# A change to a kernel

A Trainium2 kernel in Tile. Each change is traced through the code before it is run; then its result is given, and at the end why.

## The inputs

From the reference program:

~~~python
D_MODEL = 1024
BATCH = 1
SEQ = 256
DEPTH = 2
GRID_W = 64
CTX_LEN = 256
EPS = 1e-6
ROPE_BASE = 10000.0
ATTN_BLOCK = 128
A_HEADS = 4
A_DK = 128
A_DV = 128
A_WIDTH = A_HEADS * A_DK
HGRN_CHUNK = 16
B_HEADS = 4
B_HALF = 64
B_DV = 2 * B_HALF
B_WIDTH = B_HEADS * B_DV
EVEN_IN = 5 * A_WIDTH + 3 * B_WIDTH
C_HEADS = 16
C_KV_HEADS = 4
C_HEAD_DIM = 64
C_WINDOW = 128
ODD_IN = (C_HEADS + 2 * C_KV_HEADS) * C_HEAD_DIM
N_EXPERTS = 16
N_GROUPS = 4
EXPERTS_PER_GROUP = N_EXPERTS // N_GROUPS
TOP_K = 2
D_EXPERT = 1024
MOE_BLOCK = 128
N_EVEN = (DEPTH + 1) // 2
N_ODD = DEPTH // 2
F32 = jnp.float32
DEPTH_2 = 1
D_MIX = D_MODEL
ATTN_HEADS = 4
QK_NOPE_DIM = 128
QK_ROPE_DIM = 64
QK_HEAD_DIM = QK_NOPE_DIM + QK_ROPE_DIM
V_HEAD_DIM = 128
ATTN_WIDTH = ATTN_HEADS * V_HEAD_DIM
Q_LORA_RANK = 256
KV_LORA_RANK = 128
ROPE_THETA = 10000.0
Q_BLOCK = 128
LRU_WIDTH = D_MIX - ATTN_WIDTH
LRU_HEADS = 4
LRU_BLOCK = LRU_WIDTH // LRU_HEADS
CONV_WIDTH = 4
LRU_C = 8.0
D_FF_EXPERT = 256
def setup_inputs(seed=0):
    out = dict(first_inputs(seed))
    for name, value in second_inputs(seed + 1).items():
        if name != "x":
            out[name + "_2"] = value
    return out
def setup_inputs(seed=0):
    import zlib
    import numpy as np
    out = dict(_drawn_inputs(seed))
    spreads = {}
    factors = {'norm_mix_g': 2.769,
     'hgrn_lb_logits': 8.0,
     'hgrn_onorm_g': 4.229,
     'diff_subln_g': 3.317,
     'swa_sink': 64.0,
     'norm1_g_2': 3.122,
     'q_a_norm_2': 7.214,
     'kv_a_norm_2': 3.458,
     'q_norm_2': 8.0,
     'k_norm_2': 8.0,
     'lru_ba_2': 27.114,
     'lru_bx_2': 8.0,
     'attn_out_norm_2': 14.962,
     'lru_out_norm_2': 15.319,
     'b_router_group_2': 18.319,
     'b_router_expert_2': 27.913,
     'conv_b_2': 2.985,
     'norm2_g_2': 5.454}
    for name, (base, spread) in spreads.items():
        noise = np.random.default_rng([zlib.crc32(name.encode()), seed]).standard_normal(out[name].shape)
        drawn = base * np.exp(spread * noise) if base else spread * noise
        out[name] = __import__('jax').numpy.asarray(drawn.astype(out[name].dtype))
    for name, factor in factors.items():
        out[name] = (out[name] * factor).astype(out[name].dtype)
    return out
~~~

## The kernel

This version passes the check below. Parts that the changes do not touch are left out, as marked.

~~~python
import itertools
from contextlib import ExitStack
import numpy as np
import concourse.bass as bass
from concourse import mybir
from concourse.ap import AP
F32 = mybir.dt.float32
F32R = mybir.dt.float32r
BF16 = mybir.dt.bfloat16
I32 = mybir.dt.int32
U8 = mybir.dt.uint8
AF = mybir.ActivationFunctionType
# ... lines 13 to 16 left out
P = 128
D = 1024
KT = 8
# ... lines 20 to 29 left out
V_AB = 160
NVEC = 119, 176
NVR = 3
C_ID, C_TRI, C_SEL, C_GW, C_EW, C_TOK, C_E0 = 0, 128, 256, 258, 262, 294, 296
C_RK, C_LOW4, C_LOW8, C_ROW = 328, 344, 360, 424
NCST = 440
# ... lines 36 to 38 left out
PLAN = (96, 64, 96, 32) + (96, 64, 96, 64) + (96, 96, 64, 96) + (96, 64, 96, 64)
# ... lines 40 to 45 left out
def _consts():
# ... lines 47 to 58 left out
    half = 32
    inv = (1.0 / (np.float32(10000.0) ** (np.arange(0, half, 2, dtype=np.float32) / np.float32(half)))).astype(np.float32)
    ar = (t // 64).astype(np.float32)[:, None] * inv
    ac = (t % 64).astype(np.float32)[:, None] * inv
    ang = np.concatenate([ar, ar, ac, ac], -1).astype(np.float32)
    cs = np.cos(ang.astype(np.float64)).astype(np.float32).T
    sn = np.sin(ang.astype(np.float64)).astype(np.float32).T
# ... lines 66 to 84 left out
    for rank, i in enumerate(place):
        c[:, C_RK + i] = rank
        c[:, C_ROW + rank] = sum(PLAN[:i]) - sum(PLAN) % -P
    for col, n in ((C_LOW4, 4), (C_LOW8, 8)):
        c[:, col:col + n * n] = np.tri(n, n, -1).reshape(-1)
# ... lines 90 to 94 left out
    e[:, D_HM:D_HM + 1024] = m.reshape(P, 1024)
# ... lines 96 to 118 left out
        p, k, c = i
        h = KT // 2
        if isinstance(k, slice):
            return self.t[k.start // h][p, k.start % h:k.start % h + k.stop - k.start, c]
        return self.t[k // h][p, k % h, c]
class K:
    caps = (PLAN, 64, PLAN2)
    def __init__(self, tc, ins, out):
# ... lines 127 to 133 stand in the diff
    def t(self, pool, shape, tag, dt=F32, **kw):
        self.n += 1
        return pool.tile(list(shape), dt, name=f"{tag}_{self.n}", tag=tag, **kw)
    def pool(self, st, **kw):
        return st.enter_context(self.tc.tile_pool(**kw))
    def w2(self, pool, shape, dt=F32):
        return self.t(self.B or pool, shape, "w2", dt, bufs=self.nw2)
    def w4(self, pool, shape, dt=F32):
        return self.t(pool, shape, "w4", dt, bufs=self.nw4)
# ... lines 143 to 151 left out
    def setup(self, ctx, pages):
        tc, nc, I = self.tc, self.nc, self.I
        self.const = self.pool(ctx, name="const", bufs=1)
        self.pg = self.pool(ctx, name="pg", bufs=pages)
        self.npg = pages
        self.sm = self.pool(ctx, name="sm", bufs=4)
        cst = self.cst = self.const.tile([P, NCST], F32, name="cst")
        nc.sync.dma_start(out=cst, in_=I["cst"])
        self.idn = cst[:, C_ID:C_ID + P]
        self.late = self.pool(ctx, name="late", bufs=1, reuse_waits="tile")
        self.xs = Tokens([self.const.tile([P, 2, D], F32, name="xs"), self.t(self.late, [P, 2, D], "pg")])
        self.ones_b = self.const.tile([P, P], BF16, name="ones_b")
        nc.vector.memset(self.ones_b, 1.0)
        self.tri_b = self.const.tile([P, P], BF16, name="tri_b")
        nc.vector.tensor_copy(self.tri_b, cst[:, C_TRI:C_TRI + P])
        self.wn = 0
        self.nh = self.const.tile([P, 8], F32, name="nh")
        nc.vector.memset(self.nh, -0.5)
    def vectors(self, ps, vr):
        nc = self.nc
        nc.scalar.dma_start(out=vr, in_=self.I["vecs"].rearrange("(a p) n -> p a n", a=NVR))
        tp = self.t(ps, [P, NVR, P], "tp")
        for i in range(NVR):
            nc.tensor.transpose(tp[:, i, :], vr[:, i, :], self.idn)
        self.vc = self.const.tile([P, NVR * P], F32, name="vc")
        nc.vector.tensor_copy(self.vc, tp.rearrange("p a n -> p (a n)"))
        sg = self.t(self.sm, [P, 24], "sg", bufs=1)
        nc.scalar.activation(out=sg, in_=self.vc[:, 0:24], func=AF.Sigmoid)
        self.st = self.const.tile([P, 2, KT, 32], F32, name="st")
        nc.vector.memset(self.st, 0.0)
        for i, (s, j) in enumerate(((0, 0), (0, 1), (1, 0))):
            nc.vector.tensor_tensor(out=self.st[:, s, :, j], in0=self.vc[:, i * 8:(i + 1) * 8],
                                    in1=sg[:, i * 8:(i + 1) * 8], op=ALU.mult)
    def ada_chunk(self, ps, which, j, parts):
        nc, I = self.nc, self.I
        w = I["ada_w"][which] if which < 2 else I["w_ada_2"]
        s = 0 if which < 2 else 1
        wt = self.page(w[j])
        pa = self.t(ps, [P, 512], "ad", bufs=1) if which == 2 and j >= 4 else self.t(ps, [P, 512], "mm")
        for kk in range(2):
            for g in range(4):
# ... lines 193 to 199 stand in the diff
        self.rope = self.t(A, [P, 640], "rope", bufs=1)
        self.nc.sync.dma_start(out=self.rope, in_=self.I["cst2"][:, D_ROPE:D_ROPE + 640])
    def ada(self, ps, parts, which, vecs):
        nc = self.nc
        if which not in self.ac:
            self.ac[which] = self.const.tile([P, 6, KT, 2], F32, name=f"ac{which}")
        for v in vecs:
            for half in (range(2) if isinstance(v, int) else (v[1],)):
                v = v if isinstance(v, int) else v[0]
                pt = self.ada_chunk(ps, which, 2 * v + half, parts)
                pc = self.t(ps, [P, 4, P], "tp")
                for b in range(4):
                    nc.tensor.transpose(pc[:, b, :], pt[:, b * P:(b + 1) * P], self.idn)
                s = self.t(self.sm, [P, 4, 2], "ads")
                nc.vector.reduce_sum(out=s, in_=apx(pc, 0, [[P, 4], [1, 2], [32, 4]]), axis=AX.X)
# ... lines 215 to 220 stand in the diff
                                            in1=gcol.unsqueeze(2).to_broadcast([P, KT, 2]))
    def as_row(self, ps, tag, which, v, who, row):
        nc = self.nc
        for half in range(2):
            pr = self.t(ps, [P, 512], tag)
            for b in range(4):
                c = self.ac[which][:, v, half * 4 + b, who:who + 1]
                nc.tensor.matmul(out=pr[:, b * P:(b + 1) * P], lhsT=c.to_broadcast([P, P]), rhs=self.idn, start=True, stop=True)
            nc.scalar.copy(out=row[:, half * 512:(half + 1) * 512], in_=pr)
        return row
    def rstd(self, src, n, pool):
# ... lines 232 to 234 left out
        nc.scalar.activation(out=junk, in_=src, func=AF.Square, accum_out=ss)
# ... lines 236 to 243 left out
    def h_transposed(self, ps, pool, hT, tiles, acol, bcol, src=None):
        nc = self.nc
        for g0 in range(0, len(tiles), 2):
            who = tiles[g0][1]
            xn = []
            for ti, _ in tiles[g0:g0 + 2]:
                xi = self.xs[:, ti, :] if src is None else src[ti]
                r = self.rstd(xi, D, pool)
                x = self.w4(pool, [P, D])
                nc.vector.tensor_scalar(out=x, in0=xi, scalar1=r, scalar2=None, op0=ALU.mult)
                xn.append(x)
            self.transposed(ps, pool, hT, g0, who, xn, acol, bcol)
    def transposed(self, ps, pool, hT, g0, who, xn, acol, bcol):
        nc = self.nc
        for k2 in range(0, KT, 2):
            tp = self.t(ps, [P, 2, 2, P], "tp")
            for kk in range(2):
                for j in range(2):
                    nc.tensor.transpose(tp[:, kk, j, :], xn[j][:, (k2 + kk) * P:(k2 + kk + 1) * P], self.idn)
            f = self.w2(pool, [P, 2, 256])
            for kk in range(2):
                k = k2 + kk
                i = tp[:, kk].rearrange("p j t -> p (j t)")
                if kk:
                    nc.vector.tensor_scalar(out=f[:, kk, :], in0=i, scalar1=acol[:, k, who:who + 1],
                                            scalar2=bcol[:, k, who:who + 1], op0=ALU.mult, op1=ALU.add)
                else:
                    nc.scalar.activation(out=f[:, kk, :], in_=i, func=AF.Identity, scale=acol[:, k, who:who + 1],
                                         bias=bcol[:, k, who:who + 1])
            o = [x[:, k2:k2 + 2, g0 * P:(g0 + 2) * P] for x in hT]
            nc.scalar.copy(out=o[0], in_=f)
            nc.vector.tensor_tensor(out=o[1], in0=f, in1=o[0].bitcast(F32), op=ALU.subtract)
    def split(self, pool, w, tag, bufs, copy=None):
        nc = self.nc
        tags = [tag] * 2 if isinstance(tag, str) else tag
        bufs = [bufs] * 2 if isinstance(bufs, int) else bufs
        hi, lo = [], []
        for x, g, n in zip(w.t, tags, bufs):
# ... lines 282 to 284 left out
            for k in range(0, x.shape[1], m):
                (copy or nc.scalar.copy)(out=t[:, k:k + m], in_=x[:, k:k + m])
# ... lines 287 to 290 left out
    def proj_tok(self, ps, hT, t, w, c0, n):
        pm = self.t(ps, [P, n], "mm")
        ops = [(k, i, j) for k in range(KT) for i, j in ((0, 0), (0, 1), (1, 0))]
        for m, (k, i, j) in enumerate(ops):
# ... lines 295 to 297 left out
    def proj_feat(self, ps, hT, w, c0, t0, nt):
        pm = self.t(ps, [P, nt], "mm")
        ops = [(k, i, j) for k in range(KT) for i, j in ((0, 0), (0, 1), (1, 0))]
        for m, (k, i, j) in enumerate(ops):
# ... lines 302 to 304 left out
    def lower_bounds(self):
        nc, sm = self.nc, self.sm
        l = [self.vc[:, V_LB + 8 * i:V_LB + 8 * i + 8] for i in range(3)]
# ... lines 308 to 318 left out
        self.lb = self.const.tile([P, 8], F32, name="lb")
        self.olb = self.const.tile([P, 8], F32, name="olb")
        nc.vector.tensor_tensor(out=self.lb, in0=e[:, 0, :], in1=s, op=ALU.mult)
        nc.vector.tensor_scalar(out=self.olb, in0=self.lb, scalar1=-1.0, scalar2=1.0, op0=ALU.mult, op1=ALU.add)
    def head_norm(self, ps, A, o, gate, col, yT, slot):
        nc = self.nc
        sq = self.w2(A, [P, 4, P])
# ... lines 326 to 329 left out
        y = self.w2(A, [P, 4, P])
        nc.vector.tensor_tensor(out=y, in0=o, in1=r.unsqueeze(2).to_broadcast([P, 4, P]), op=ALU.mult)
        tp = self.t(ps, [P, 4, P], "tp")
        for n in range(4):
            nc.tensor.transpose(tp[:, n, :], y[:, n, :], self.idn)
        o = yT[:, slot, :]
        if gate is None:
            nc.scalar.activation(out=o, in_=tp.rearrange("p n t -> p (n t)"), func=AF.Copy, scale=col)
# ... lines 338 to 340 left out
    def hgrn_head(self, ps, A, hT, w, h, vt, yT):
        nc = self.nc
        pq = self.proj_feat(ps, hT, w, 0, 0, 512)
        sq = self.w2(A, [P, 512])
        nc.scalar.activation(out=sq, in_=pq, func=AF.Sigmoid)
        q = self.w2(A, [P, 512])
        nc.vector.scalar_tensor_tensor(out=q, in0=pq, scalar=float(P) ** -0.5, in1=sq, op0=ALU.mult, op1=ALU.mult)
        T = self.w4(A, [P, 2, 512])
        K2 = self.w4(A, [P, 2, 512])
        for d in range(2):
            pf = self.proj_feat(ps, hT, w, (1 + d) * P, 0, 512)
            sf = self.w2(A, [P, 512])
            nc.scalar.activation(out=sf, in_=pf, func=AF.Sigmoid)
            c = d * 4 + h
            nc.vector.tensor_scalar(out=T[:, 1 - d, :], in0=sf, scalar1=self.olb[:, c:c + 1], scalar2=self.lb[:, c:c + 1],
                                    op0=ALU.mult, op1=ALU.add)
            nc.scalar.activation(out=K2[:, d, :], in_=T[:, 1 - d, :], func=AF.Copy, scale=-1.0, bias=1.0)
        ks = self.w2(A, [P, 512])
        self.tt(ks, K2[:, 0, :], K2[:, 1, :], ALU.add)
        Q2 = self.w4(A, [P, 2, 512])
        nc.vector.tensor_tensor(out=Q2, in0=T, in1=q.unsqueeze(1).to_broadcast([P, 2, 512]), op=ALU.mult)
        yield
        pd = self.t(ps, [P, 4, P], "lv")
        for n in range(4):
            nc.tensor.matmul(out=pd[:, n, :], lhsT=ks[:, n * P:(n + 1) * P], rhs=q[:, n * P:(n + 1) * P], start=True, stop=True)
        Pm = self.w2(A, [P, 4, P])
        nc.scalar.copy(out=Pm, in_=pd)
        Tb = self.w4(A, [P, 1024])
        for l in range(7):
            b, nl = 1 << l, 512 >> l
            kc = self.w2(A, [P, 512])
            nc.scalar.copy(out=kc, in_=apx(K2, 0, [[2 * b, 256 >> l], [512 + b, 2], [1, b]]))
            pl = self.t(ps, [P, 4, P], "lv")
# ... lines 374 to 376 left out
            nc.vector.copy_predicated(out=Pm, mask=self.hm[:, l, :].unsqueeze(1).to_broadcast([P, 4, P]), data=pl)
            qv = apx(Q2, 0, [[512 + b, 2], [2 * b, nl // 2], [1, b]])
            nc.vector.tensor_tensor(out=qv, in0=qv, in1=apx(T, 1, [[nl - 1, 2], [2, nl // 2], [0, b]]), op=ALU.mult)
            for d in range(2):
                kv = apx(K2, d * (512 + b), [[2 * b, nl // 2], [1, b]])
                nc.vector.tensor_tensor(out=kv, in0=kv, in1=apx(T, (1 - d) * (nl + 1), [[2, nl // 2], [0, b]]), op=ALU.mult)
            Tn = Tb[:, 1024 - 2 * nl:1024 - nl].rearrange("p (d n) -> p d n", d=2)
            nc.vector.tensor_tensor(out=Tn, in0=apx(T, 0, [[nl, 2], [2, nl // 2]]), in1=apx(T, 1, [[nl, 2], [2, nl // 2]]), op=ALU.mult)
            T = Tn
# ... lines 386 to 419 left out
        self.head_norm(ps, A, po, sg, self.vc[:, V_ON:V_ON + 1], yT, h)
        yield
    def rope_t(self, ps, A, src, out):
        nc = self.nc
        pr = self.t(ps, [P, 256], "lv")
        nc.tensor.matmul(out=pr, lhsT=self.rope[:, 0:P], rhs=src, start=True, stop=True)
        a = self.w2(A, [P, 256])
        nc.vector.tensor_tensor(out=a, in0=pr, in1=self.rope[:, 384:640], op=ALU.mult)
        nc.vector.tensor_tensor(out=out, in0=src, in1=self.rope[:, 128:384], op=ALU.mult)
        nc.vector.tensor_tensor(out=out, in0=out, in1=a, op=ALU.add)
    def diff_lambda(self):
        nc, sm = self.nc, self.sm
        dl = self.t(sm, [P, 2, 2, 64], "dl", bufs=1)
        nc.sync.dma_start(out=dl.rearrange("p a b c -> p (a b c)"), in_=self.I["diff_lambda"].rearrange("o a b -> o (a b)").broadcast_to([P, 256]))
        pr = self.t(sm, [P, 2, 64], "dlp", bufs=1)
        nc.vector.tensor_tensor(out=pr, in0=dl[:, :, 0, :], in1=dl[:, :, 1, :], op=ALU.mult)
        s = self.t(sm, [P, 2], "dls", bufs=1)
        nc.vector.reduce_sum(out=s, in_=pr, axis=AX.X)
        nc.scalar.activation(out=s, in_=s, func=AF.Exp)
        self.lam = self.const.tile([P, 1], F32, name="lam")
        nc.vector.tensor_tensor(out=self.lam, in0=s[:, 0:1], in1=s[:, 1:2], op=ALU.subtract)
        nc.vector.tensor_scalar(out=self.lam, in0=self.lam, scalar1=0.2, scalar2=None, op0=ALU.add)
        self.subg = self.const.tile([P, 1], F32, name="subg")
        nc.vector.tensor_scalar(out=self.subg, in0=self.vc[:, V_SUB:V_SUB + 1], scalar1=0.8, scalar2=None, op0=ALU.mult)
    def diff_head(self, ps, A, hT, w, c0, h, vt, yT):
        nc = self.nc
        qk = []
        for i in range(2):
            pm = self.proj_feat(ps, hT, w, c0 + i * P, 0, 512)
            raw = self.w2(A, [P, 256])
            nc.scalar.copy(out=raw, in_=pm[:, 0:256])
            t = self.w2(A, [P, 512])
            nc.scalar.copy(out=t[:, 256:512], in_=pm[:, 256:512])
# ... lines 453 to 457 left out
        for ti in range(4):
            k0, nk = (0, 512) if ti < 2 else (256, 256)
            nt = nk // P
            pr, rc = [], []
            for m in range(2):
                sc = self.t(ps, [P, nk], "lv")
# ... lines 464 to 468 left out
                p_ = self.w2(A, [P, nk])
                s_ = self.t(self.sm, [P, 1], "s")
                nc.scalar.activation(out=p_, in_=sc, func=AF.Exp, scale=0.125, bias=mx, accum_out=s_)
                r_ = self.t(self.sm, [P, 1], "r")
                nc.vector.reciprocal(out=r_, in_=s_)
                pr.append(p_)
                rc.append(r_)
            nc.vector.tensor_tensor(out=rc[1], in0=rc[1], in1=self.lam, op=ALU.mult)
            nc.scalar.activation(out=pr[1], in_=pr[1], func=AF.Copy, scale=rc[1])
            nc.vector.scalar_tensor_tensor(out=pr[0], in0=pr[0], scalar=rc[0], in1=pr[1], op0=ALU.mult, op1=ALU.subtract)
            tp = self.t(ps, [P, nt, P], "tp")
            for j in range(nt):
                nc.tensor.transpose(tp[:, j, :], pr[0][:, j * P:(j + 1) * P], self.idn)
            aT = self.w2(A, [P, nt, P])
            nc.scalar.copy(out=aT, in_=tp)
# ... lines 484 to 487 left out
        self.head_norm(ps, A, po, None, self.subg, yT, 4 + h)
        yield
    def out_proj(self, ps, A, yT, w, tiles, rows, layer, tmp=None, x0=None):
        nc = self.nc
        for ti in tiles:
            for half in range(2):
                pm = self.proj_tok(ps, yT, ti, w[half], 0, 512)
                g = rows[ti // 2][:, half * 512:(half + 1) * 512]
                t = tmp() if tmp else self.w2(A, [P, 512])
                nc.vector.tensor_tensor(out=t, in0=pm, in1=g, op=ALU.mult)
                x = self.xs[:, ti, half * 512:(half + 1) * 512]
                o = x if x0 is None else x0[ti][:, half * 512:(half + 1) * 512]
                (nc.vector if half else nc.gpsimd).tensor_tensor(out=x, in0=o, in1=t, op=ALU.add)
            self.router(ps, A, layer, ti)
    def begin_B(self, name):
        self.stB = ExitStack()
        self.B = self.pool(self.stB, name=name, bufs=2, side="right", reuse_waits="tile")
        return self.B
    def end_B(self, st, n, name, h=True):
        self.stB.close()
        self.B = None
        self.stB = ExitStack()
        if h:
            H = self.pool(self.stB, name=f"H{name}", bufs=1, side="right", reuse_waits="tile")
            self.h = tuple(self.t(H, [P, 2, D], f"h{i}", F32R) for i in range(2))
        self.ahead = [self.pool(self.stB, name=f"pg{name}", bufs=n, side="right", reuse_waits="tile")] * n
        return self.pool(st, name=f"Y{name}", bufs=1, side="right", reuse_waits="tile")
    def split_y(self, A, yT, tags):
        hi, lo = (self.t(A, list(yT.shape), tag, F32R, bufs=1) for tag in tags)
        for k in range(0, KT, 2):
            self.nc.scalar.copy(out=hi[:, k:k + 2, :], in_=yT[:, k:k + 2, :])
            self.nc.vector.tensor_tensor(out=lo[:, k:k + 2, :], in0=yT[:, k:k + 2, :], in1=hi[:, k:k + 2, :].bitcast(F32),
                                         op=ALU.subtract)
        return hi, lo
    def router_start(self, ps, A, layer):
        nc, I = self.nc, self.I
# ... lines 524 to 532 left out
        if layer < 2:
            nc.sync.dma_start(out=self.lb, in_=I["router_b"].unsqueeze(0).broadcast_to([P, nl]))
# ... lines 535 to 541 left out
        a = self.ac[layer]
        pb = self.t(ps, [P, nw, nl], "lv")
# ... lines 544 to 552 left out
        else:
            self.tt(self.rb, pb, self.lb.unsqueeze(1), ALU.add)
    def router(self, ps, A, layer, t):
# ... lines 556 to 558 left out
        junk = self.w4(A, [P, D])
        ss = self.t(self.sm, [P, 1], "ss")
        nc.scalar.activation(out=junk, in_=x, func=AF.Square, accum_out=ss)
        nc.vector.tensor_scalar(out=ss, in0=ss, scalar1=1.0 / D, scalar2=EPS, op0=ALU.mult, op1=ALU.add)
        r = self.t(self.sm, [P, 1], f"rr{t}", bufs=1)
        nc.gpsimd.tensor_tensor(out=r, in0=ss, in1=self.nh[:, 0:1], op=ALU.pow)
        if self.h:
            hi, lo = (y[:, t, :] for y in self.h)
            nc.scalar.activation(out=hi, in_=x, func=AF.Copy, scale=r)
            nc.vector.scalar_tensor_tensor(out=lo, in0=x, scalar=r, in1=hi.bitcast(F32), op0=ALU.mult, op1=ALU.subtract)
        self.rr.append(r)
        for k4 in range(2):
            tp = self.t(ps, [P, 4, P], "tp")
            for kk in range(4):
                k = k4 * 4 + kk
                nc.tensor.transpose(tp[:, kk, :], x[:, k * P:(k + 1) * P], self.idn)
            (nc.vector.tensor_copy if k4 else nc.scalar.copy)(out=xT[:, k4 * 4:k4 * 4 + 4, :], in_=tp)
        nl = self.rb.shape[2]
        pl = self.t(ps, [P, nl], "lv")
        for k in range(KT):
            nc.tensor.matmul(out=pl, lhsT=xT[:, k, :], rhs=self.rwa[w][:, k, :], start=(k == 0), stop=(k == KT - 1))
        nc.vector.scalar_tensor_tensor(out=self.L[:, t, :], in0=pl, scalar=r, in1=self.rb[:, w, :], op0=ALU.mult, op1=ALU.add)
    def mixer0(self):
# ... lines 582 to 588 stand in the diff
            for i in range(4):
# ... lines 590 to 596 stand in the diff
            hT = tuple(self.t(A, [P, KT, 512], f"hT{i}", F32R, bufs=1) for i in range(2))
            self.h_transposed(ps, A, hT, [(0, 0), (1, 0), (2, 1), (3, 1)], acol, bcol, x0)
            def weights(src):
                return self.split(A, self.page(src), "wh", 3)
            vt, dv = (self.t(A, [P, 4, 512], n, bufs=1) for n in ("vt", "dv"))
            w = weights(I["w0a"][0])
            self.hm = self.t(A, [P, 8, P], "hm", U8, bufs=1)
            hm = self.w4(A, [P, 1024])
            nc.sync.dma_start(out=hm, in_=I["cst2"][:, D_HM:D_HM + 1024])
            nc.vector.tensor_copy(self.hm.rearrange("p l t -> p (l t)"), hm)
            self.rope_tables(A)
# ... lines 608 to 613 stand in the diff
                w = weights(I["w0a"][1])
                for t in range(4):
                    nc.scalar.copy(out=dv[:, t, :], in_=self.proj_tok(ps, hT, t, w, 0, 512))
            def H(h):
                if h not in hg:
                    hg[h] = self.hgrn_head(ps, A, hT, weights(I["w0b"][h]), h, vt, yT)
                next(hg[h])
            def F(h):
                if h not in df:
# ... lines 623 to 631 stand in the diff
            self.router_start(ps, A, 0)
            g1 = [self.as_row(ps, "lv", 0, 2, who, self.w4(A, [P, D])) for who in range(2)]
            x0 = []
            for i in range(4):
                x = self.w4(A, [P, D])
                nc.scalar.dma_start(out=x, in_=I["x" if i < 2 else "ctx"][0, (i % 2) * P:(i % 2 + 1) * P, :])
                x0.append(x)
            wo = []
            for half in range(2):
                w = self.page(I["even_w_out"][half])
                wo.append(self.split(A, w, ("wh", "vt" if half else "wh"), (3, 1 if half else 3)))
            self.out_proj(ps, A, self.split_y(A, yT, ("hT0", "hT1")), wo, range(4), g1, 0, x0=x0)
# ... lines 644 to 652 stand in the diff
            self.gain(1, 1, self.vc[:, V_NM1:V_NM1 + 8])
            self.rope_tables(B)
            swa = self.t(B, [P, 256], "swa", bufs=1)
            nc.sync.dma_start(out=swa, in_=I["cst2"][:, D_SWA + P:D_SWA + 384])
            sink = self.t(A, [P, 16], "sink", bufs=1)
            nc.sync.dma_start(out=sink, in_=I["swa_sink"].broadcast_to([P, 16]))
            nsink = self.t(A, [P, 16], "nsink", bufs=1)
            self.ts(nsink, sink, -1.0, ALU.mult)
            hT = tuple(self.t(B, [P, KT, 512], f"hT{i}", F32R, bufs=1) for i in range(2))
            self.h_transposed(ps, A, hT, [(0, 0), (1, 0), (2, 1), (3, 1)], self.ac[1][:, 1], self.ac[1][:, 0])
            kT = []
            w = self.split(A, w, "wh", 4)
            for b in range(2):
                pm = self.proj_feat(ps, hT, w, b * P, 0, 512)
                raw = self.w2(A, [P, 256])
                nc.scalar.copy(out=raw, in_=pm[:, 0:256])
                t = self.t(B, [P, 512], "kT")
                nc.scalar.copy(out=t[:, 256:512], in_=pm[:, 256:512])
                self.rope_t(ps, A, raw, t[:, 0:256])
                kT.append(t)
            v = self.t(B, [P, 4, 256], "v", bufs=1)
# ... lines 674 to 680 stand in the diff
                pm = self.proj_feat(ps, hT, w, (b % 4) * P, 0, 256)
                raw = self.w2(A, [P, 256])
                nc.scalar.copy(out=raw, in_=pm)
# ... lines 684 to 694 stand in the diff
            g1 = [self.as_row(ps, "lv", 1, 2, 0, self.w4(A, [P, D]))]
            wo = []
# ... lines 697 to 703 stand in the diff
        nb = self.t(self.sm, [P, 2, 2], "nb4")
        sm = self.t(self.sm, [P, 2, 2], "sm4")
        pr = []
        for m in range(2):
            h = heads[m]
            for t in range(2):
                sc = self.t(ps, [P, 512], "lv")
# ... lines 711 to 716 left out
                p_ = self.w2(A, [P, 512])
                nc.scalar.activation(out=p_, in_=sc, func=AF.Exp, scale=0.125, bias=nb[:, m, t:t + 1], accum_out=sm[:, m, t:t + 1])
                pr.append(p_)
# ... lines 720 to 725 left out
        for m in range(2):
            kh = (b // 4) * 2 + m
            pT = self.w4(A, [P, 4, 256])
            for t in range(2):
                x = pr[2 * m + t]
                if t:
                    self.ts(x, x, sm[:, m, t:t + 1], ALU.mult)
                else:
                    nc.scalar.activation(out=x, in_=x, func=AF.Copy, scale=sm[:, m, t:t + 1])
                tp = self.t(ps, [P, 4, P], "tp")
                for j in range(4):
                    nc.tensor.transpose(tp[:, j, :], x[:, j * P:(j + 1) * P], self.idn)
                (nc.vector.tensor_copy if t else nc.scalar.copy)(out=pT[:, :, t * P:(t + 1) * P], in_=tp)
# ... lines 739 to 741 left out
        nc.vector.tensor_copy(yT[:, b, :], po)
    def early2(self, tmp):
        nc, I, A = self.nc, self.I, self.sm
# ... lines 745 to 749 left out
        nc.sync.dma_start(out=inv, in_=I["cst2"][:, D_INV:D_INV + 32])
        ang, k = (tmp[:, i:i + 64].rearrange("p (t n) -> p t n", t=2) for i in (32, 96))
        self.tt(ang, inv.unsqueeze(1).to_broadcast([P, 2, 32]), pf.unsqueeze(2).to_broadcast([P, 2, 32]), ALU.mult)
        magic = 12582912.0
        def parts_of(m):
            c, rest = [], m
            for _ in range(2):
# ... lines 757 to 770 left out
        for i, (shift, add) in enumerate(((0.25, np.pi / 2), (0.0, 0.0))):
# ... lines 772 to 779 left out
        lam = self.vc[:, V_LAM:V_LAM + 4]
# ... lines 781 to 792 left out
        self.ts(self.hb2, self.vc[:, V_BA:V_BA + 8], 0.5, ALU.mult)
    def rope_tok(self, A, x, c, s, out):
        n = x.shape[1]
        cb, sb = (a.unsqueeze(1).to_broadcast([P, n, 32]) for a in (c, s))
# ... lines 797 to 803 left out
    def mixer2(self):
        tc, nc, I = self.tc, self.nc, self.I
        self.nw2, self.nw4 = 5, 3
        with ExitStack() as st:
            A = self.pool(st, name="A2", bufs=2, reuse_waits="tile")
            ps = self.pool(st, name="psA2", bufs=2, space=PSUM, reuse_waits="tile")
            B = self.begin_B("B2")
            row = self.t(self.pg, [P, D], "pg")
# ... lines 812 to 814 left out
            wkvb = self.t(B, [P, D], "wkvb", bufs=1)
            nc.sync.dma_start(out=row, in_=I["final_norm_g"].unsqueeze(0).broadcast_to([P, D]))
# ... lines 817 to 819 left out
            nc.sync.dma_start(out=caus, in_=I["cst2"][:, D_CAUS:D_CAUS + P])
            nc.sync.dma_start(out=qn, in_=I["q_norm_2"][:, P:192].broadcast_to([P, 64]))
            nc.sync.dma_start(out=kn, in_=I["k_norm_2"][:, P:192].broadcast_to([P, 64]))
            posb = self.t(B, [P, 256], "posb", I32, bufs=1)
            nc.sync.dma_start(out=posb, in_=I["positions_2"].broadcast_to([P, 256]))
            wg = self.t(B, [P, 2, 4, P], "wg", bufs=1)
            nc.sync.dma_start(out=wg[:, 0], in_=I["lru_wa_2"][0].rearrange("h i j -> i h j"))
            nc.sync.dma_start(out=wg[:, 1], in_=I["lru_wx_2"][0].rearrange("h i j -> i h j"))
            self.gain(2, 1, self.vc[:, V_N1:V_N1 + 8])
            hT = tuple(self.t(A, [P, KT, 256], f"hT{i}", F32R, bufs=1) for i in range(2))
            xg = self.t(A, [P, 2, D], "mT", bufs=1)
            junk = self.t(A, [P, 2, D], "qkT", bufs=1)
            xn, rs = [], []
            for t in range(2):
# ... lines 834 to 837 left out
                for i, src in enumerate((x, g)):
                    nc.scalar.activation(out=junk[:, t, :], in_=src, func=AF.Square, accum_out=ss[:, i:i + 1])
                ms = self.t(self.sm, [P, 2], "ms2f", bufs=2)
                self.ts(ms, ss, 1.0 / D, ALU.mult)
# ... lines 842 to 845 left out
                n = self.w4(A, [P, D])
# ... lines 847 to 849 left out
            self.transposed(ps, A, hT, 0, 0, xn, self.ac[2][:, 1], self.ac[2][:, 0])
            for t in range(2):
                nc.scalar.activation(out=self.xs[:, t, :], in_=xg[:, t, :], func=AF.Copy, scale=rs[t][:, 0:1])
            mT = self.t(A, [P, KT, 256], "mT", bufs=1)
            lat = self.t(B, [P, 2, 448], "lat", bufs=1)
            w0 = self.split(A, w0, "wh", 2)
            for t in range(2):
                nc.scalar.copy(out=lat[:, t, :], in_=self.proj_tok(ps, hT, t, w0, 0, 448))
            gl = self.lru_gate(ps, A, B, hT)
            ada = [lambda v=v, i=i: self.ada(ps, A, 2, ((v, i),)) for v in (2, 4, 3, 5) for i in range(2)]
            lru = self.lru(ps, A, B, hT, gl, wg, posb, mT)
            wos = []
            def wo():
                half = len(wos)
                w = self.page(I["w_out_2"][half])
                wos.append(self.split(A, w, ("hT0", "hT1") if half else ("wh", "wh"), 1 if half else 2))
            todo = iter(ada[0:3] + [lru, None, None, *ada[3:4], lru, None, *ada[4:5], lru, *ada[5:], wo, wo])
# ... lines 867 to 872 left out
            Y = self.end_B(st, PA2, "2", h=False)
            self.ffn_gain(2)
            self.router_start(ps, A, 2)
            g1 = [self.as_row(ps, "lv", 2, 2, 0, self.w4(A, [P, D]))]
            self.out_proj(ps, A, self.split_y(A, mT, ("qkT", "aux")), wos, range(2), g1, 2, lambda: self.t(Y, [P, 512], "t", bufs=2))
    def mla(self, ps, A, B, lat, wqb, wkvb, qn, kn, caus, mT, fill):
# ... lines 879 to 958 left out
        for t in range(2):
# ... lines 960 to 965 left out
            for h0 in range(2):
# ... lines 967 to 979 left out
                for i in range(nh):
                    nc.scalar.activation(out=p_[:, i, :], in_=sc[:, i, :], func=AF.Exp, scale=scale, bias=mx[:, i:i + 1],
                                         accum_out=s_[:, h0 + 2 * i:h0 + 2 * i + 1])
# ... lines 983 to 1012 left out
    def lru(self, ps, A, B, hT, gl, wg, posb, mT):
# ... lines 1014 to 1080 left out
        pr = self.t(ps, [P, 2, P], "lv")
# ... lines 1082 to 1088 left out
    def tt(self, out, a, b, op):
        self.nc.vector.tensor_tensor(out=out, in0=a, in1=b, op=op)
# ... lines 1091 to 1127 left out
    def route_sigmoid(self, R, L, nt, normed):
# ... lines 1129 to 1135 left out
        pr = self.t(R, [P, nt * 4, 6], "prs")
# ... lines 1137 to 1142 left out
        goh, _ = self.first_max(R, gs, self.cst[:, C_GW:C_GW + 4], "goh")
        rk = self.ranks(R, sg, 4)
        oh = self.chosen(R, rk, goh, E, 4)
        def weights():
            wt = self.t(R, [P, 2, nt], "wt")
# ... lines 1148 to 1156 left out
    def route_softmax(self, R, L, nt, normed):
# ... lines 1158 to 1164 left out
        def weights():
# ... lines 1166 to 1179 left out
            wt = self.t(R, [P, 2, nt], "wt")
# ... lines 1181 to 1187 left out
    def slots(self, ps, R, oh, nt, E, plan):
# ... lines 1189 to 1191 left out
        pr = self.t(ps, [P, nt + 1, E], "x")
# ... lines 1193 to 1249 left out
    def pick(self, R, oh, g, tag):
        _, _, nt, E = oh.shape
# ... lines 1252 to 1270 left out
    def beyond(self, R, oh, info, nt, E, plan, ob):
        nc = self.nc
        rank, base, cap, _ = info
# ... lines 1274 to 1300 left out
        nc, nt, ps = self.nc, s.nt, s.ps
# ... lines 1302 to 1337 left out
    def block(self, s, base):
# ... lines 1339 to 1350 left out
        for j in range(2):
            a = self.t(M, [P, n], "sa", bufs=1)
            nc.vector.scalar_tensor_tensor(out=a, in0=s.rows[j], scalar=sid, in1=s.rows[2 + j], op0=ALU.is_equal, op1=ALU.mult,
                                           accum_out=w[:, j:j + 1])
# ... lines 1355 to 1376 left out
    def scatter(self, s, blocks, n=P, last=False):
        nc = self.nc
        parts = []
# ... lines 1380 to 1394 left out
    def expert_wide(self, s, src, x64, x32, s0):
        nc, ps, M = self.nc, s.ps, s.M
# ... lines 1397 to 1399 left out
        for k2 in range(0, KT, 2):
            if s.base is None:
# ... lines 1402 to 1404 left out
                rows = [[w[:, kk, :] for w in ws] for kk in range(2)]
# ... lines 1406 to 1440 left out
        py = self.t(ps, [P, 512], "py", bufs=1) if x64 else None
# ... lines 1442 to 1464 left out
        nc, ps, M = self.nc, s.ps, s.M
# ... lines 1466 to 1493 left out
        py = [self.t(ps, [P, 512], f"py{h}", bufs=1) for h in range(2)]
# ... lines 1495 to 1509 left out
    def moe(self, layer, plan, npages):
        tc, nc, I = self.tc, self.nc, self.I
# ... lines 1512 to 1516 left out
        with ExitStack() as st:
            M = self.pool(st, name=f"M{layer}", bufs=2, reuse_waits="tile")
            G = self.pool(st, name=f"G{layer}", bufs=1, reuse_waits="tile")
            P2 = self.pool(st, name=f"P{layer}", bufs=npages, reuse_waits="tile") if npages else None
            ps = self.pool(st, name=f"psM{layer}", bufs=2, space=PSUM, reuse_waits="tile")
            self.own = self.ahead + [P2] * npages
            self.pools = self.ahead + [self.late] * (layer > 0) + [self.pg] * self.npg + [P2] * npages
            if self.ahead:
                st.enter_context(self.stB)
                self.ahead = []
            s = type("S", (), {})()
            s.M, s.ps, s.nt, s.layer, s.blk, s.base, s.nw4 = M, ps, nt, layer, {}, None, (6, 3, 3)[layer]
# ... lines 1529 to 1540 left out
            e0 = self.cst[:, C_E0:C_E0 + 32]
# ... lines 1542 to 1544 left out
            nc.vector.scalar_tensor_tensor(out=self.iota.rearrange("p (a b) -> p a b", b=32), scalar=32.0, op0=ALU.mult, op1=ALU.add,
                                           in0=e0[:, 0:nx // 32].unsqueeze(2).to_broadcast([P, nx // 32, 32]),
                                           in1=e0.unsqueeze(1).to_broadcast([P, nx // 32, 32]))
            L = self.L
            def normed():
                s.h, self.h = self.h, None
                missing = () if s.h else range(nt)
                s.h = s.h or tuple(self.t(M, [P, nt, D], f"h{i}", F32R, bufs=1) for i in range(2))
                for t in missing:
                    x = self.t(M, [P, D], "w4", bufs=s.nw4)
                    nc.scalar.activation(out=x, in_=self.xs[:, t, :], func=AF.Copy, scale=self.rr[t])
                    nc.scalar.copy(out=s.h[0][:, t, :], in_=x)
# ... lines 1557 to 1559 left out
            s.g2 = [self.as_row(ps, "x", layer, 5, w, self.t(M, [P, D], "w4", bufs=s.nw4)) for w in range(nw)]
            s.ei = self.places(s, G, info[3], E) if info[3] is not None else None
            s.rows = self.slot_rows(s, (sl[:, 0, :], sl[:, 1, :]), ("tp", "py0") if layer == 2 else None)
            if nt == 4:
# ... lines 1564 to 1566 left out
                self.tt(s.ds, self.ac[0][:, 3, :, 1], self.ac[0][:, 3, :, 0], ALU.subtract)
# ... lines 1568 to 1581 left out
            def need(k):
                while s.got < k:
                    next(s.todo[0])
            def ready():
                if len(s.rows) > 2:
                    return
                wt = weights()
                s.rows += self.slot_rows(s, (wt[:, 0, :], wt[:, 1, :]))
# ... lines 1590 to 1592 left out
            s.todo = [None, None]
            def work():
                for g in s.todo:
                    if g:
                        next(g, None)
            def finish(i):
                if s.todo[i]:
                    for _ in s.todo[i]:
                        pass
                s.todo[i] = None
            s.work, s.need, s.got = work, need, 0
            def scatter_to(n, last=False):
                nonlocal done
                b = range(done // P, -(-n // P) if last else n // P)
                if b:
                    finish(1)
                    s.todo[1] = self.scatter(s, b, n - b[-1] * P if last else P, last)
                    done = (b[-1] + 1) * P
            s.todo[0] = itertools.chain(*[fill(x) for x in spans[:2]])
            for i, r in enumerate(rounds):
                if i:
                    finish(0)
                    if i + 1 < len(rounds):
                        s.todo[0] = fill(spans[i + 1])
                for p, ne in r:
# ... lines 1618 to 1626 left out
                    while len(late) > (layer == 2 and p + ne < E):
                        g, e = late.pop(0)
                        for _ in g:
# ... lines 1630 to 1636 left out
    def slot_rows(self, s, cols, tags=None):
        out = []
        for i, src in enumerate(cols):
            pr = self.t(s.ps, [P, s.nt, P], tags[i], bufs=1) if tags else self.t(s.ps, [P, s.nt, P], "x")
            for t in range(s.nt):
                self.nc.tensor.matmul(out=pr[:, t, :], lhsT=src[:, t:t + 1].to_broadcast([P, P]), rhs=self.idn, start=True, stop=True)
            r = self.t(s.M, [P, s.nt * P], f"row{self.nrow % 4}", bufs=1)
            self.nrow += 1
            self.nc.scalar.copy(out=r, in_=pr.rearrange("p t n -> p (t n)"))
# ... lines 1646 to 1651 left out
    def overflow(self, s, G, slo, end, nbl, E, ob, srcs, xtile):
# ... lines 1653 to 1658 left out
        with tc.If(n > 0):
            s.rows = self.slot_rows(s, (slo[:, 0, :], slo[:, 1, :])) + s.rows[2:]
            with tc.For_i(0, n, 1) as i:
# ... lines 1662 to 1672 left out
                for _ in self.gather(s, G, slo, s.base, ob, xT):
# ... lines 1674 to 1676 left out
                if s.layer < 2:
                    self.expert_wide(s, src, (xT, 0), None, 0)
                else:
                    for _ in self.expert_narrow(s, [src], xT, 0, 0):
                        pass
                for _ in self.scatter(s, [0], ob):
                    pass
                self.ts(it, it, 1.0, ALU.add)
# ... lines 1685 to 1697 stand in the diff
    a = {n: np.ascontiguousarray(v) for n, v in inputs.items()}
    d = dict(a)
    vec = [a["c"], a["c_ctx"], a["c_2"], a["norm_mix_g"][0], a["norm_mix_g"][1], a["norm1_g_2"], a["hgrn_lb_logits"],
           a["hgrn_onorm_g"], a["diff_subln_g"], a["q_a_norm_2"], a["kv_a_norm_2"], a["conv_w_2"], a["conv_b_2"],
           a["lru_ba_2"], a["lru_bx_2"], a["lru_lambda_2"], a["attn_out_norm_2"], a["lru_out_norm_2"],
           a["q_norm_2"][0, :P], a["k_norm_2"][0, :P]]
    v = np.concatenate([np.reshape(i, -1) for i in vec])
    vr = np.zeros((NVR * P, P), np.float32)
    vr[:NVEC[0]] = v.reshape(NVEC[0], P)
    v = [a["norm_ffn_g"][0], a["norm_ffn_g"][1], a["norm2_g_2"], a["final_norm_g"], a["ada_b"], a["b_ada_2"]]
    vr[P:P + NVEC[1]] = np.concatenate([np.reshape(i, -1) for i in v]).reshape(NVEC[1], P)
    d["vecs"] = vr
    d["cst"], d["cst2"] = _consts()
    w = a["even_w_in"][0].reshape(KT, P, 8, 512)
    def pg(x):
        return np.ascontiguousarray(x.transpose(1, 0, 2))
    q, ff, fb, i, g, dq, dk, dv = (w[:, :, j] for j in range(8))
    def cols(x, n):
        x = x.reshape(*x.shape[:-2], KT, P, x.shape[-1] // n, n)
        return np.ascontiguousarray(np.moveaxis(x, (-2, -3, -4), (-4, -3, -2)))
    def pairs(x):
# ... lines 1719 to 1724 stand in the diff
    d["moe2_gu"] = np.stack([a[n][0].reshape(32, KT, P, 256).transpose(0, 2, 1, 3) for n in ("w_gate_2", "w_up_2")], 1)
    d["moe2_d"] = np.ascontiguousarray(a["w_down_2"][0].reshape(32, 2, P, D).transpose(0, 2, 1, 3))
    d["w0a"] = np.stack([pg(i), pg(dv)])
    d["w0b"] = np.stack([pg(np.concatenate([x[:, :, h * P:(h + 1) * P] for x in (q, ff, fb, g)], -1)) for h in range(4)])
    d["w0c"] = np.stack([pg(np.concatenate([x[:, :, h * P:(h + 1) * P] for x in (dq, dk)], -1)) for h in range(4)])
    perm = np.concatenate([np.arange(64) + 64 * (8 * g + i + 4 * m) for g in range(2) for i in range(4) for m in range(2)])
    w = a["odd_w_qkv"][0]
    w = np.concatenate([w[:, :D][:, perm], w[:, D:]], 1).reshape(KT, P, 3, 512)
    d["w1"] = np.ascontiguousarray(w.transpose(2, 1, 0, 3))
    d["w1o"] = cols(a["odd_w_out"][0][perm], 512)
    w = a["w_in_2"][0].reshape(KT, P, 1472)
# ... lines 1736 to 1742 stand in the diff
        "b_router_expert_2", "moe2_gu", "moe2_d"]
def kernel(**inputs):
    import concourse.bacc as _bacc
    import concourse.tile as _tile
    from concourse.bass_utils import run_bass_kernel_spmd as _run
    arrays = prepare({n: np.asarray(v) for n, v in inputs.items()})
    nc = _bacc.Bacc("TRN2", target_bir_lowering=False, num_devices=1)
    ins = {n: nc.dram_tensor(f"in_{n}_dram", a.shape, mybir.dt.from_np(a.dtype), kind="ExternalInput").ap()
           for n, a in arrays.items()}
    out = nc.dram_tensor("out_0_dram", (1, 256, D), F32, kind="ExternalOutput").ap()
# ... lines 1753 to 1756 left out
~~~

## The check

Each version is built for the chip and then run in the instruction-level simulator with its race detector on. The run must end, and the outputs must be finite and agree with the reference within bounds. A version can fail by a data race, a semaphore race, a deadlock, NaN or inf, wrong values, a read of memory that it has not written, or a refusal by the build. The simulator fills memory that was never written with NaN and refuses most reads of bytes that still belong to an earlier tile. Tile gives a tile its slot at its first write; tiles of one tag take their slots in the order in which the code first writes them, while other ready work may be reordered; a deadlock over slots is found when the kernel is built. The race detector takes semaphore waits and drains, with what follows from them, as order. Queue order serves between TensorE's matmuls and transposes, except in the row-tile case below; on another engine it does not order a compute instruction's write after an earlier compute instruction's read, whatever the distance. It also counts as data races, when nothing orders them, two engines on one PSUM bank and 32-partition quadrant, reads included; two matmuls from different row tiles of one tiling mode into one bank and quadrant; and two Pool instructions in which different Q7 cores both read or both write the same 16 partitions, the cores being counted from each operand's start partition. A wait on an engine's compute instruction covers its earlier compute instructions. Most reads of SBUF or PSUM bytes last written under another tensor's name are refused, padding included.

## Change 1, to the kernel above

~~~diff
--- before.py
+++ after.py
@@ -127,7 +127,7 @@
         self.tc, self.nc, self.I, self.out = tc, tc.nc, ins, out
         self.n = 0
         self.ac = {}
-        self.nw2, self.nw4 = 10, 7
+        self.nw2, self.nw4 = 8, 6
         self.B = self.h = None
         self.ahead = []
         self.nrow = 0
@@ -193,7 +193,7 @@
                 k = g + 4 * kk
                 nc.tensor.matmul(out=pa[32 * g:32 * g + 32, :], lhsT=self.st[:, s, k, :],
                                  rhs=wt[:, k, :], start=(kk == 0), stop=(kk == 1))
-        pt = self.w2(parts, [P, 512]) if which == 2 and j >= 4 else self.t(parts, [P, 512], "part")
+        pt = self.w2(parts, [P, 512])
         (nc.scalar.copy if j % 2 else nc.vector.tensor_copy)(out=pt, in_=pa)
         return pt
     def rope_tables(self, A):
@@ -215,6 +215,35 @@
                 c = V_AB + which * 48 + v * 8 + half * 4
                 nc.vector.tensor_tensor(out=self.ac[which][:, v, half * 4:half * 4 + 4, :], in0=s,
                                         in1=self.vc[:, c:c + 4].unsqueeze(2).to_broadcast([P, 4, 2]), op=ALU.add)
+    def c_rows(self, ps, pool, who):
+        nc = self.nc
+        rows = self.t(pool, [P, 2, D], "crow", bufs=1)
+        for i, (s, j) in enumerate(who):
+            for half in range(2):
+                pr = self.t(ps, [P, 512], "lv")
+                for b in range(4):
+                    c = self.st[:, s, half * 4 + b, j:j + 1]
+                    nc.tensor.matmul(out=pr[:, b * P:(b + 1) * P], lhsT=c.to_broadcast([P, P]), rhs=self.idn, start=True, stop=True)
+                nc.scalar.copy(out=rows[:, i, half * 512:(half + 1) * 512], in_=pr)
+        return rows
+    def ada_rows(self, pool, rows, which, vecs):
+        nc = self.nc
+        if which not in self.ac:
+            self.ac[which] = self.const.tile([P, 6, KT, 2], F32, name=f"ac{which}")
+        n = 2 if which < 2 else 1
+        w = self.I["ada_wt"][which] if which < 2 else self.I["ada_wt2"]
+        for v in vecs:
+            acc = self.t(pool, [P, KT, 2], "acc")
+            for b in range(KT):
+                wt = self.t(pool, [P, D], "adw", bufs=3)
+                nc.gpsimd.dma_start(out=wt, in_=w[v * KT + b])
+                for j in range(n):
+                    o = wt if j == n - 1 else self.t(pool, [P, D], "adw", bufs=3)
+                    nc.gpsimd.tensor_tensor(out=o, in0=wt, in1=rows[:, j], op=ALU.mult)
+                    nc.scalar.activation(out=o, in_=o, func=AF.Copy, accum_out=acc[:, b, j:j + 1])
+            c = V_AB + which * 48 + v * 8
+            o = self.ac[which][:, v]
+            self.tt(o, acc if n == 2 else acc[:, :, 0:1].to_broadcast([P, KT, 2]), self.vc[:, c:c + 8].unsqueeze(2).to_broadcast([P, KT, 2]), ALU.add)
     def gain(self, which, v, gcol):
         a = self.ac[which][:, v]
         self.nc.vector.scalar_tensor_tensor(out=a, in0=a, scalar=1.0, op0=ALU.add, op1=ALU.mult,
@@ -582,7 +611,7 @@
         tc, nc, I = self.tc, self.nc, self.I
         with ExitStack() as st:
             A = self.pool(st, name="A", bufs=2, reuse_waits="tile")
-            parts = self.pool(st, name="parts", bufs=3, reuse_waits="tile")
+            parts = self.pool(st, name="parts", bufs=2, reuse_waits="tile")
             ps = self.pool(st, name="psA", bufs=2, space=PSUM, reuse_waits="tile")
             self.vectors(ps, self.w2(A, [P, NVR, P]))
             x0 = []
@@ -590,7 +619,7 @@
                 x = self.w4(A, [P, D])
                 nc.scalar.dma_start(out=x, in_=I["x" if i < 2 else "ctx"][0, (i % 2) * P:(i % 2 + 1) * P, :])
                 x0.append(x)
-            self.ada(ps, parts, 0, (1, 0))
+            self.ada(ps, A, 0, (1, 0))
             self.gain(0, 1, self.vc[:, V_NM0:V_NM0 + 8])
             acol, bcol = self.ac[0][:, 1], self.ac[0][:, 0]
             self.lower_bounds()
@@ -608,6 +637,7 @@
             self.diff_lambda()
             for t in range(4):
                 nc.scalar.copy(out=vt[:, t, :], in_=self.proj_tok(ps, hT, t, w, 0, 512))
+            rows = self.c_rows(ps, parts, ((0, 0), (0, 1)))
             yT = Columns(self.xs)
             hg, df = {}, {}
             def dval(_=0):
@@ -623,9 +653,9 @@
                     df[h] = self.diff_head(ps, A, hT, weights(I["w0c"][h]), 0, h, dv, yT)
                 next(df[h])
             def a0(v):
-                self.ada(ps, parts, 0, (v,))
+                self.ada_rows(parts, rows, 0, (v,))
             def a1(v):
-                self.ada(ps, parts, 1, (v,))
+                self.ada_rows(parts, rows, 1, (v,))
             for f, v in ((H, 0), (H, 0), (H, 0), (H, 0), (a0, 2), (dval, 0), (F, 0), (F, 0), (H, 1), (F, 0), (H, 1), (H, 1), (H, 1), (a0, 4), (F, 1), (F, 1), (H, 2), (F, 1), (a1, 1), (H, 2), (H, 2), (H, 2), (a0, 3), (F, 2), (F, 2), (H, 3), (F, 2), (H, 3), (H, 3), (H, 3), (a0, 5), (F, 3), (F, 3), (a1, 0), (F, 3), (a1, 2)):
                 f(v)
             self.ffn_gain(0)
@@ -644,9 +674,9 @@
     def mixer1(self):
         tc, nc, I = self.tc, self.nc, self.I
         with ExitStack() as st:
-            self.nw4 = 5
+            self.nw2, self.nw4 = 6, 5
             A = self.pool(st, name="A1", bufs=2, reuse_waits="tile")
-            parts = self.pool(st, name="parts1", bufs=3, reuse_waits="tile")
+            parts = self.pool(st, name="parts1", bufs=2, reuse_waits="tile")
             ps = self.pool(st, name="psA1", bufs=2, space=PSUM, reuse_waits="tile")
             B = self.begin_B("B1")
             w = self.page(I["w1"][2])
@@ -674,7 +704,8 @@
             for t in range(4):
                 nc.scalar.copy(out=v[:, t, :], in_=self.proj_tok(ps, hT, t, w, 256, 256))
             yT = self.t(A, [P, KT, 256], "yT1", bufs=1)
-            todo = [(w_, (v_, h_)) for w_, v_ in ((1, 4), (1, 3), (1, 5), (2, 1), (2, 0)) for h_ in range(2)]
+            rows = self.c_rows(ps, B, ((0, 0), (0, 1)))
+            todo = [(1, 4), None, (1, 3), None, (1, 5), None, (2, 1), (2, 0)]
             for b in range(8):
                 if b % 4 == 0:
                     w = self.split(A, self.page(I["w1"][b // 4]), "wh", 4)
@@ -684,11 +715,10 @@
                 q = self.w2(A, [P, 256])
                 self.rope_t(ps, A, raw, q)
                 self.swa_block(ps, A, q, kT[b // 4], v, b, sink, nsink, swa, yT)
-                for _ in range((1, 1, 1, 1, 1, 1, 1, 1)[b]):
-                    w_, v_ = todo.pop(0)
-                    self.ada(ps, parts, w_, (v_,))
-            for w_, v_ in todo:
-                self.ada(ps, parts, w_, (v_,))
+                if todo[b]:
+                    if b == 6:
+                        rows = self.c_rows(ps, B, ((1, 0),))
+                    self.ada_rows(B, rows, todo[b][0], todo[b][1:])
             Y = self.end_B(st, PA1, "1")
             self.ffn_gain(1)
             self.router_start(ps, A, 1)
@@ -697,7 +727,7 @@
             for half in range(2):
                 w = self.page(I["w1o"][half])
                 wo.append(self.split(A, w, "wh", 4))
-            self.out_proj(ps, A, self.split_y(Y, yT, ("y0", "y1")), wo, range(2), g1, 1, lambda: self.t(parts, [P, 512], "part"))
+            self.out_proj(ps, A, self.split_y(Y, yT, ("y0", "y1")), wo, range(2), g1, 1, lambda: self.t(parts, [P, 512], "part", bufs=1))
     def swa_block(self, ps, A, q, k, v, b, sink, nsink, swa, yT):
         nc = self.nc
         heads = [(b // 4) * 8 + (b % 4) + 4 * m for m in range(2)]
@@ -1685,13 +1715,13 @@
 def body(tc, ins, out):
     with ExitStack() as ctx:
         k = K(tc, ins, out)
-        k.setup(ctx, 6)
+        k.setup(ctx, 5)
         k.mixer0()
-        k.moe(0, k.caps[0], 2)
+        k.moe(0, k.caps[0], 3)
         k.mixer1()
-        k.moe(1, k.caps[1], 4)
+        k.moe(1, k.caps[1], 5)
         k.mixer2()
-        k.moe(2, k.caps[2], 0)
+        k.moe(2, k.caps[2], 1)
         for t in range(2):
             tc.nc.sync.dma_start(out=out.rearrange("o (t p) d -> p (o t) d", p=P)[:, t, :], in_=k.xs[:, t, :])
 def prepare(inputs):
@@ -1719,6 +1749,8 @@
         x = x.reshape(*x.shape[:-2], x.shape[-2] // (2 * P), 2, P, x.shape[-1])
         return np.moveaxis(x, -2, -3)
     d["ada_w"], d["w_ada_2"] = cols(a["ada_w"], 512), cols(a["w_ada_2"][0], 512)
+    d["ada_wt"] = np.ascontiguousarray(a["ada_w"].transpose(0, 2, 1)).reshape(2, 48, P, D)
+    d["ada_wt2"] = np.ascontiguousarray(a["w_ada_2"][0].T).reshape(48, P, D)
     d["even_w_out"], d["w_out_2"] = cols(a["even_w_out"][0], 512), cols(a["w_out_2"][0], 512)
     d["moe_gu"] = np.stack([pairs(a["moe_w_gate"]), pairs(a["moe_w_up"])], 3)
     d["moe_d"] = np.ascontiguousarray(pairs(a["moe_w_down"]))
@@ -1736,7 +1768,7 @@
     d["w2a"] = pg(w[:, :, :448])
     d["w2b"] = np.ascontiguousarray(w[:, :, 448:].reshape(KT, P, 2, 512).transpose(2, 1, 0, 3))
     return {n: d[n] for n in _INS}
-_INS = ["x", "ctx", "vecs", "cst", "cst2", "w0a", "w0b", "w0c", "ada_w", "even_w_out", "diff_lambda",
+_INS = ["x", "ctx", "vecs", "cst", "cst2", "w0a", "w0b", "w0c", "ada_w", "ada_wt", "ada_wt2", "even_w_out", "diff_lambda",
         "router_w", "router_b", "moe_gu", "moe_d",
         "final_norm_g", "swa_sink", "w1", "w1o", "w_ada_2", "positions_2", "w2a", "w2b", "q_norm_2", "k_norm_2", "w_q_b_2",
         "w_kv_b_2", "lru_wa_2", "lru_wx_2", "w_out_2", "w_router_group_2", "b_router_group_2", "w_router_expert_2",
~~~

### Trace

1. Hunks in order.
- `__init__`: `nw2, nw4` go 10, 7 → 8, 6 (slots of tags `w2`, 2 KiB, and `w4`, 4 KiB, in mixer0).
- `ada_chunk`: `pt` always comes from `w2`; tag `part` leaves it. PSUM tags stay.
- New `c_rows`: tag `crow` (8 KiB, one slot), PSUM tag `lv`. New `ada_rows`: tags `acc` (64 B), `adw` (4 KiB, 3 slots), Pool DMA, Pool multiply, ACT accumulate, DVE add into `self.ac`.
- mixer0: `parts` has 2 bufs, the first `ada` goes to `A`, `rows` is built after `vt`, `a0`/`a1` call `ada_rows`.
- mixer1: `nw2` 6, `rows` in `B`, new `todo`, `part` with one slot in `out_proj`.
- `body`: 5 pages in `pg`; `moe` gets 3, 5, 1 own pages.
- `prepare`/`_INS`: `ada_wt`, `ada_wt2`.

2. Does `w2` for `pt` fit? mixer0: `self.B` is None, so `self.B or pool` gives `A`, which the call now passes. Four chunks (v=1 halves 0, 1; v=0 halves 0, 1), each read by four transposes and then free; `vr` is the only older `w2` tile. In mixer2 the remaining calls have v in 2..5, so j = 2v+half ≥ 4, which already took `w2`. All 128 partitions of `pa` are written by g = 0..3 before the copy. Closed.

3. `c_rows`, values. `self.vc[:, k]` holds element k·128+p of `c`, and `self.st[:, s, k, j]` its SiLU. The matmul with `lhsT=c.to_broadcast([P, P])` and `rhs=self.idn` gives out[i, n] = c[n] on every partition, so `rows[:, i, half*512+b*128+n]` is element (4·half+b)·128+n. First trip: half 0, b 0 covers 0..127; last: half 1, b 3 covers 896..1023. Each of the four blocks has `start=True` on its own columns and nothing accumulates, so the bit clearing by a later block does no harm: the Trainium skill, page "PSUM — Partial Sum Buffer", says only bits are cleared, not data. `pr` is 2 KiB, one bank; the ACT copy depends on all four and Tile orders same-bank accesses.

4. Indices (s, j). `self.st` is filled for (0,0), (0,1), (1,0) from `c`, `c_ctx`, `c_2`. mixer0 and mixer1 use ((0,0),(0,1)); the b = 6 rows use ((1,0),), so only `rows[:, 0]` is written. For which = 2, n = 1, so only `rows[:, 0]` is read. The unwritten half stays unread.

5. `ada_rows`, weights. `ada_w` transposed and reshaped to (2, 48, 128, 1024): block v·8+b has row p = output column v·1024+b·128+p, over all 1024 inputs. Its product with `rows[:, j]` summed along the free axis is the output element at partition p, block b, which is what `ac[:, v, b, j]` holds in the old path (`half*4+b`). The bias `vc[:, c:c+8]` with c = 160+48·which+8v matches the old column `c + half*4`. Last trip: which 1, v 5, b 7 uses block 47. For layer 2, `w_ada_2[0].T` gives the same layout.

6. `ac[2]` column 1: the old path gave only bias (zero lane), the new one repeats column 0. Does a reader use column 1 for layer 2? Printed readers use who 0 (`self.transposed(ps, A, hT, 0, 0, ...)`, `as_row(ps, "lv", 2, 2, 0, ...)`), and v = 0, 1 feed only `transposed`. No effect.

7. Slots of `adw`, n = 2. b=0: `wt0`, then `o` for j=0 takes a second slot, j=1 writes in place into `wt0`. b=1: `wt1` third slot; its `o` needs a slot, free once ACT has read the first `o` or `wt0`, both issued earlier and dependent on nothing later. b=7 repeats this. At n = 1, one slot per b. No cycle. `acc` has two slots, read by one add.

8. Races in that loop. j=0 reads `wt`, j=1 reads and overwrites it, both on Pool: a write after a read on one engine, which Pool's queue order does not order in this detector. Tile records WAR on tile accesses and generates the semaphores; all operands start at partition 0, so each Q7 core touches its own 16 partitions. The next DMA into the slot waits on the release, which depends on all accessors. ACT `out=o, in_=o` is an exact in-place pass at equal addresses.

9. Legality. Pool `tensor_tensor` has three SBUF fp32 operands; no PSUM. The Pool DMA is plain fp32, [128, 1024], 4 KiB runs. `AF.Copy` with `accum_out`: the kernel has `Square` with `accum_out` and `Copy` with scale; the skill page "ScalarE activation tables: per-element evaluation and per-set limits" describes the accumulator as summing fp32 results whatever the table. `acc[:, :, 0:1]` is written for all b = 0..7 before the add.

10. Coverage of vectors. Layer 0: 1, 0 by `ada`; 2, 4, 3, 5 by `a0`. Layer 1: 1, 0, 2 by `a1`; 4, 3, 5 at b = 0, 2, 4. Layer 2: 1, 0 at b = 6, 7; the rest in mixer2. `todo[b][1:]` is `(4,)`, a tuple. b = 1, 3, 5 are None and skipped. At b = 6 the single `crow` slot is reused after b = 4's last Pool read, already issued.

11. `w4` at 6 in mixer0. Start: four `x0` tiles, then `xn`; the `rstd` junk's tag is left out. Supposing `w4`: x0 ×4 + junk + xn0 = 6; for the second tile x0[0] and the first junk are free, giving junk and xn1. End: `g1` 2 + `x0` 4 = 6 exactly. The router's junk for ti=0 is first written after both halves consumed x0[0]; junk dies at the Square. If `xT` (line left out) is `w4`, its first write comes after junk, and takes that slot. In later trips another x0 is free. Fits, unless a left-out line holds another.

12. `w2` at 8 and 6. mixer0: `hgrn_head` at its first yield holds `q`, `ks`; `diff_head` uses two `t`, two `p_`, one `aT`: even counted together, 7. mixer1 in `B`: `q` plus four `p_` makes 5 of 6; lines 711 to 716 and 720 to 725 are not shown and could add one. Since `pt` no longer competes there, 6 looks chosen for this.

13. Space. mixer0: +8 +12 +0.1 −6 in `parts`, −4 and −4 in `A`, −8 page: about −2 KiB. mixer1: +20.1 −8 in `B`, −4 in `parts`, −8 page: about +0.1. `moe` layers keep 8, 10 and 6 pages of `pg` plus own. mixer2 shrinks by a page. No growth beyond about 0.1 KiB. `part` with one slot: each `t` is consumed by the add before the next write.

14. Weighing: no fault follows from the printed lines. The remaining risk is a slot deadlock in `w4` or `w2` from hidden holders, then a builder objection to `Copy` with accumulation. The riskiest new access is the in-place Pool write to `wt` followed by ACT's accumulate, closed by `o = wt if j == n - 1`, which makes the overwrite the last use of the weights. The forecast is a pass.

Verdict before the run: it passes the check (chance of passing: 77 in 100).

### Result

The version passed the check. It also gave the right result on a Trainium2 chip.

## Why change 1 passed

A near version read memory that it had not written, or went out of bounds:

~~~text
RuntimeError: Attempt to read data for sbuf tensor ac2_9516 (id: 1427) accessed memory that's partially uninitialized
~~~

From that version to this one:

~~~diff
--- before.py
+++ after.py
@@ -243,6 +243,6 @@
                     nc.scalar.activation(out=o, in_=o, func=AF.Copy, accum_out=acc[:, b, j:j + 1])
             c = V_AB + which * 48 + v * 8
-            o = self.ac[which][:, v, :, 0:n]
-            self.tt(o, acc[:, :, 0:n], self.vc[:, c:c + 8].unsqueeze(2).to_broadcast([P, KT, n]), ALU.add)
+            o = self.ac[which][:, v]
+            self.tt(o, acc if n == 2 else acc[:, :, 0:1].to_broadcast([P, KT, 2]), self.vc[:, c:c + 8].unsqueeze(2).to_broadcast([P, KT, 2]), ALU.add)
     def gain(self, which, v, gcol):
         a = self.ac[which][:, v]
~~~

The easiest place to break is `self.ac[2]`, a `[P, 6, KT, 2]` tile. Layer 2 has one condition, so `ada_rows` runs with `n = 1`, and the accumulator fills only `acc[:, b, 0:1]`. Yet `self.gain(2, 1, ...)` in mixer2 takes `a = self.ac[which][:, v]`, both columns, as `in0` with `[P, KT, 2]` shapes. Column 1 must therefore hold something, although the printed `transposed` call uses only who 0.

The lines that keep it right are `o = self.ac[which][:, v]` and `acc[:, :, 0:1].to_broadcast([P, KT, 2])`: both columns are written from the one initialised accumulator column, and `acc`'s own column 1 is never read. The near version wrote `self.ac[which][:, v, :, 0:n]`, column 0 alone, and its run reported a partially uninitialised read of `ac2_9516`. The message names the tile, not the reader; the reader is likely `gain`, which spans written and unwritten columns.

The deciding rule is the check's: memory must be written before it is read. It comes from the message. Where it applies here comes from the code. The old path wrote both columns too, since the `ada` reduction fills `s` of `[P, 4, 2]`.

The trace in hindsight. The forecast was right. Steps 3, 5 and 9 decided it: the row layout, the weight blocks and the reading of only `acc[:, :, 0:1]`.

Step 6 is false: "v = 0, 1 feed only `transposed`". `gain(2, 1, ...)` also reads v = 1, in both columns. Its "No effect" concerned values; the write of column 1 is what the near version lacked, and the trace never named that risk. Step 12 also errs in "Since `pt` no longer competes there": in mixer1 the old `pt` came from tag `part` (which 1, or which 2 with j < 4), so it never took a `w2` slot there.

The space sums in step 13 recount to about −1.9 and +0.1 KiB. Steps 11, 12 and part of 13 rested on left-out lines. The pass settles the doubts in step 14: no slot deadlock in `w2` or `w4`, and no refusal of `Copy` with `accum_out`.

To carry over. When a producer is rewritten to compute fewer columns of a shared tile, list every reader of that tile, including in-place updates such as `gain` that take the full slice, and check that each column they span is written first.
